# A change to a kernel

A Trainium2 kernel in Tile. Each change is traced through the code before it is run; then its result is given, and at the end why.

## The inputs

From the reference program:

~~~python
D_MODEL = 1024
BATCH = 1
SEQ = 1024
DEPTH = 1
DEC_BATCH = 8
DEC_SEQ = 1
PAST_LEN = 2048
PAGE_SIZE = 128
WINDOW = 128
ATT_BLOCK = 128
HEAD_DIM = 64
N_Q_HEADS = 8
N_KV_HEADS = 2
GQA_GROUP = N_Q_HEADS // N_KV_HEADS
ATT_WIDTH = N_Q_HEADS * HEAD_DIM
KV_WIDTH = N_KV_HEADS * HEAD_DIM
N_BUCKETS = 32
MAX_DISTANCE = WINDOW
M_HEADS = 4
M_DV = (D_MODEL // 2) // M_HEADS
M_DK = M_DV // 2
M_WIDTH = M_HEADS * M_DV
M_QK_WIDTH = M_HEADS * M_DK
MLSTM_CHUNK = 64
D_FF = -(-8 * D_MODEL // (3 * 256)) * 256
N_IN = ATT_WIDTH + 2 * KV_WIDTH + 2 * M_QK_WIDTH + 2 * M_WIDTH + 2 * M_HEADS + 2 * D_MODEL
EPS = 1e-6
NEG = -1e30
kernel_name = 'hybrid_swa_sink_mlstm_decoder_step'
_drawn_inputs = setup_inputs
def setup_inputs(seed: int = 0) -> dict:
    key = jax.random.key(seed)
    ks = jax.random.split(key, 24)
    f32 = jnp.float32
    def nrm(k, shape, scale):
        return scale * jax.random.normal(k, shape, f32)
    win_buf = min(WINDOW, PAST_LEN)
    b_if = jnp.stack([nrm(ks[9], (DEPTH, M_HEADS), 0.1),
                      jnp.linspace(3.0, 6.0, M_HEADS)[None, :] + nrm(ks[10], (DEPTH, M_HEADS), 0.1)], axis=1)
    return {
        'x_prompt': nrm(ks[0], (BATCH, SEQ, D_MODEL), 1.0),
        'x_sample': nrm(ks[1], (DEC_BATCH, DEC_SEQ, D_MODEL), 1.0),
        'cache_k_win': nrm(ks[2], (DEPTH, DEC_BATCH, win_buf, N_KV_HEADS, HEAD_DIM), 1.0),
        'cache_v_win': nrm(ks[3], (DEPTH, DEC_BATCH, win_buf, N_KV_HEADS, HEAD_DIM), 1.0),
        'state_mlstm_C': nrm(ks[4], (DEPTH, DEC_BATCH, M_HEADS, M_DV, M_DK), 0.1),
        'state_mlstm_n': nrm(ks[5], (DEPTH, DEC_BATCH, M_HEADS, M_DK), 0.1),
        'state_mlstm_m': nrm(ks[6], (DEPTH, DEC_BATCH, M_HEADS), 1.0),
        'rel_bias': nrm(ks[7], (N_BUCKETS, N_Q_HEADS), 0.1),
        'w_in': nrm(ks[8], (DEPTH, D_MODEL, N_IN), D_MODEL ** -0.5),
        'b_if': b_if,
        'sinks': nrm(ks[11], (DEPTH, N_Q_HEADS), 0.5),
        'g_attn_norm': 1.0 + nrm(ks[12], (DEPTH, D_MODEL), 0.05),
        'g_head': 1.0 + nrm(ks[13], (DEPTH, M_WIDTH), 0.05),
        'w_att_out': nrm(ks[14], (DEPTH, ATT_WIDTH, D_MODEL), ATT_WIDTH ** -0.5),
        'w_mlstm_out': nrm(ks[15], (DEPTH, M_WIDTH, D_MODEL), M_WIDTH ** -0.5),
        'w_out': nrm(ks[16], (DEPTH, D_MODEL, D_MODEL), D_MODEL ** -0.5),
        'g_ffn_norm': 1.0 + nrm(ks[17], (DEPTH, D_MODEL), 0.05),
        'w_gate': nrm(ks[18], (DEPTH, D_MODEL, D_FF), D_MODEL ** -0.5),
        'w_up': nrm(ks[19], (DEPTH, D_MODEL, D_FF), D_MODEL ** -0.5),
        'w_down': nrm(ks[20], (DEPTH, D_FF, D_MODEL), D_FF ** -0.5),
        'g_final': 1.0 + nrm(ks[21], (D_MODEL,), 0.05),
    }
def setup_inputs(seed=0):
    import zlib
    import numpy as np
    out = dict(_drawn_inputs(seed))
    spreads = {}
    factors = {'rel_bias': 7.089, 'sinks': 8.0, 'g_head': 3.493}
    for name, (base, spread) in spreads.items():
        noise = np.random.default_rng([zlib.crc32(name.encode()), seed]).standard_normal(out[name].shape)
        drawn = base * np.exp(spread * noise) if base else spread * noise
        out[name] = __import__('jax').numpy.asarray(drawn.astype(out[name].dtype))
    for name, factor in factors.items():
        out[name] = (out[name] * factor).astype(out[name].dtype)
    return out
~~~

## The kernel

This version passes the check below. Parts that the changes do not touch are left out, as marked.

~~~python
# ... lines 1 to 3 stand in the diff
import concourse.bass as bass
import concourse.tile as tile
from concourse import mybir
from concourse._compat import with_exitstack
F32 = mybir.dt.float32
F32R = mybir.dt.float32r
BF16 = mybir.dt.bfloat16
AF = mybir.ActivationFunctionType
ALU = mybir.AluOpType
AX = mybir.AxisListType
PSUM = bass.MemoryType.PSUM
DRAM = bass.MemoryType.DRAM
P = 128
D = 1024
NP = 1024
NS = 8
NT = NP + NS
CW = 344
NCH = 3
CHUNKS = (0, 344), (344, 688), (688, 1032)
KD = D // P
NB = NP // P
# ... lines 26 to 34 stand in the diff
MS = (11, 2, 6)
AS = (6, 4, 2, 1, 2, 1)
ROWS = 8
PER_M = 4.85
Z_OFF = [0, 1, 2, 2, 3, 4, 0]
LAST = (4, 5)
WARM = (17, 3, 3, 4)
START = 4
PER_A = 2.7
AHEAD = 1
LEAD = 1
A_OFF = [0, 2, 3]
EVERY = (2, 2)
ET = mybir.EngineType
IN_ORDER = (ET.PE, ET.SP, ET.Pool)
C_Q, C_K, C_V, C_MQ, C_MK, C_MV, C_O, C_I, C_GA, C_GM = (
# ... lines 51 to 73 left out
def decoder_step(ctx, tc, x_prompt, x_sample, cache_k, cache_v, st_c, st_n, st_m, rel_bias, w_in, b_if, sinks,
# ... lines 75 to 81 left out
    hp = early.enter_context(tc.tile_pool(name="hp", bufs=4, side="right"))
# ... lines 83 to 89 left out
    dp = ctx.enter_context(tc.tile_pool(name="dp", bufs=1, space=DRAM))
    def U(name, dt=F32, shape=None):
        return up.tile(shape or [P, NT], dt, tag="u", name=name)
    def T(name, shape, dt=F32):
        return tp.tile(shape, dt, tag="t", name=name)
    def S(name, shape, bufs=None):
        return mp.tile(shape, F32, tag="s_" + name, name=name, **({"bufs": bufs} if bufs else {}))
# ... lines 97 to 102 left out
    def tt(eng, out, a, b, op):
        return eng.tensor_tensor(out=out, in0=a, in1=b, op=op)
# ... lines 105 to 109 left out
    ident, maskT, ones, grp4 = (cst[:, i * 128:(i + 1) * 128] for i in range(4))
# ... lines 111 to 116 left out
    gbc = U("gbc", shape=[P, D])
# ... lines 118 to 122 left out
        for _ in range(n):
            pe.matmul(wps, wz[:, 0:P], wz, start=True, stop=True)
    keep_warm(WARM[0])
    def x_load(t):
        xt = U(f"x{t}", shape=[P, D])
        sp.dma_start(xt[0:rows[t], :], x_tok[t])
        xs.append(xt)
    class Slice:
        def __init__(self, name, nk, srcs, width=P):
            self.name, self.nk, self.srcs, self.width = name, nk, srcs, width
# ... lines 133 to 135 left out
        def load(self):
            self.st = U("ws_" + self.name, shape=[P, 8 * P]) if self.own else wp.tile([P, 8 * P], F32, tag="ws", name="ws_" + self.name)
            for dst, src in self.srcs:
                sp.dma_start(dst(self.view(self.st)), src)
        def parts(self):
            if self.own:
                return [U(n + self.name, F32R, [P, 8 * P]) for n in ("wh_", "wl_")]
            return [wp.tile([P, 8 * P], F32R, tag=n, name=n + "_" + self.name) for n in ("wh", "wl")]
        def split(self):
            hi, lo = self.parts()
            n = self.nk * self.width
            m = 1 if n < 1024 else 2
            for i in range(m):
                ns = slice(i * n // m, (i + 1) * n // m)
                split(hi[:, ns], lo[:, ns], self.st[:, ns])
            self.w = self.view(hi), self.view(lo)
# ... lines 152 to 154 left out
    def gemm(ps, w, rhs, cs, tick=None):
# ... lines 156 to 163 left out
        for k in range(n):
            hh, hl = rhs[k]
            passes = [(w[1], hh), (w[0], hl), (w[0], hh)]
            for i, (a, b) in enumerate(passes):
# ... lines 168 to 170 left out
    def split(hi, lo, src):
        act.activation(hi, src, AF.Copy)
        tt(dve, lo, src, hi.bitcast(F32), ALU.subtract)
    wi = w_in[0]
    def head_slice(base, name):
        return wcols(wi, 0, KD, base, name)
    def q_slice(i):
        def src(kv):
            a = C_Q + kv * 256 + i * 64
            return wi[:, a:a + 64].rearrange("(k p) c -> p k c", p=P)
        return Slice(f"q{i}", KD, [(lambda t: t[:, :, 0:64], src(0)), (lambda t: t[:, :, 64:128], src(1))])
    class GateSlice(Slice):
        def __init__(self):
            Slice.__init__(self, "if", KD, [(whole, wi[:, C_I:C_I + 8].rearrange("(k p) c -> p k c", p=P))], width=8)
        def split(self):
            big, hi = self.parts()
            pool.memset(big.bitcast(F32), 0.0)
            split(hi[:, 0:64], hi[:, 64:128], self.st[:, 0:64])
            big = big.rearrange("p (k c) -> p k c", c=P)
            for q in range(4):
                pool.tensor_copy(big[:, :, 32 * q:32 * q + 4],
                                hi[:, 64 * (q // 2):64 * (q // 2) + 64].rearrange("p (k c) -> p k c", c=8)[:, :, 4 * (q % 2):4 * (q % 2) + 4].bitcast(F32))
            self.w = (big,)
    def att_slice(j):
        def src(kv):
            return w_att[0][kv * 256:kv * 256 + 256, j * P:(j + 1) * P].rearrange("(i d) c -> d i c", d=64)
        return Slice(f"wa{j}", 4, [(lambda t: t[0:64], src(0)), (lambda t: t[64:128], src(1))])
    class Side:
        def __init__(self):
            self.gens = []
        def add(self, *g):
            self.gens.extend(g)
        def step(self, n):
            while n > 0 and self.gens:
# ... lines 205 to 207 left out
                except StopIteration:
                    self.gens.pop(0)
        def drain(self):
            self.step(1 << 30)
    side = Side()
    mark = []
    line = set()
    def main_line(f, *a):
        n = len(nc.cur_bb.bb.instructions)
        f(*a)
        line.update(range(n, len(nc.cur_bb.bb.instructions)))
    class Tile:
        def __init__(self, prods, evac, per=0.0, before=None, pre=None, mm=None, after=None):
            self.prods, self.evac, self.per, self.before, self.pre, self.mm, self.after = prods, evac, per, before, pre, mm, after
    acc = [0.0]
    def start(tiles):
# ... lines 224 to 246 left out
        sl[0].split()
        norm_c(2, v2)
        sl[1].split()
        loads.pop(0).load()
        loads.pop(0).load()
        side.add(skewed([(t,) for t in range(3, NB + 1)], [norm_a, norm_b, norm_t, norm_c], [0, 1, 2, 3]), small_loads())
        return sl, loads, splits
    def run(tiles, jobs, sl, loads, splits):
        last = {}
        for n, (t, c) in enumerate(jobs):
            last[t] = n
        started = set()
        for n, (t, c) in enumerate(jobs):
# ... lines 260 to 267 left out
            def tick():
                acc[0] += rate
                if acc[0] >= 1.0 - 1e-9:
                    acc[0] -= 1.0
                    side.step(1)
            pss = []
            for i, (w, rhs) in enumerate(tile_.prods):
# ... lines 275 to 279 left out
                pss.append(ps)
                if last[t] == n and splits and not w.own:
                    main_line(splits.pop(0).split)
                    if loads:
                        loads.pop(0).load()
            main_line(tile_.evac, c, *pss)
            if tile_.after:
                tile_.after()
            if n + 2 < FIRST and len(sl) > FIRST and not mark:
                sl[n + 2].split()
            if n + 1 == START and not mark:
                mark.append(len(nc.cur_bb.bb.instructions))
    def call(f, *a):
        f(*a)
        yield
    def rstd(v):
        dve.tensor_scalar(v, v, 1.0 / D, EPS, op0=ALU.mult, op1=ALU.add)
        tt(pool, v, v, nhalf[0:v.shape[0], 0:v.shape[1]], ALU.pow)
    hhw = [hp.tile([P, 4, NT], F32R, tag="h", name=f"hh{g}") for g in range(2)]
    hlw = [hp.tile([P, 4, NT], F32R, tag="h", name=f"hl{g}") for g in range(2)]
    h = [(hhw[k // 4][:, k % 4, :], hlw[k // 4][:, k % 4, :]) for k in range(KD)]
    tiles, jobs = [], []
    def norm_a(t):
        n = rows[t]
        ss = S("xss", [P, 1], 4)
        jk = T(f"xq{t}", [P, D], BF16)
        act.activation(jk[0:n, :], xs[t][0:n, :], AF.Square, accum_out=ss[0:n, :])
        rstd(ss[0:n, :])
        xs[t] = (xs[t], ss)
    def norm_b(t, _=None):
# ... lines 310 to 312 left out
    def norm_t(t, _=None):
# ... lines 314 to 316 left out
        for g in range(2):
# ... lines 318 to 321 left out
            vs.append(v)
        return vs
    def norm_c(t, vs):
        ts_ = slice(t * P, t * P + rows[t])
        for g in range(2):
            split(hhw[g][:, :, ts_], hlw[g][:, :, ts_], vs[g])
    gcol = kp.tile([P, 12], F32, name="gcol")
    def gcol_job():
# ... lines 330 to 332 left out
        yield
# ... lines 334 to 336 left out
    ra, rb_, rc, rd_, re_, rw = (U("row" + n) for n in "abcdew")
    igr, lfr, rst, br, mr = ra, rb_, rc, rd_, re_
    def if_evac(c, ps):
        cs = slice(*CHUNKS[c])
        n = cs.stop - cs.start
        t = T(f"ifb{c}", [P, n])
# ... lines 343 to 346 left out
    mq = [U(f"mq{j}") for j in range(2)]
    mk = [U(f"mk{j}") for j in range(2)]
    mv = [U(f"mv{j}") for j in range(4)]
    def gate_rows():
# ... lines 351 to 356 left out
        dve.scalar_tensor_tensor(out=e[q4, :], in0=w1[q4, :], scalar=-1.0, in1=e[q4, :], op0=ALU.add, op1=ALU.subtract)
        act.activation(w1[q4, :], l1[q4, :], AF.Exp, scale=-1.0)
        tt(dve, e[q4, :], e[q4, :], w1[q4, :], ALU.mult)
        tt(dve, l1[q4, :], l1[q4, :], e[q4, :], ALU.subtract)
        dve.scalar_tensor_tensor(out=lfr[0:4, :], in0=z[q4, :], scalar=0.0, in1=l1[q4, :], op0=ALU.min, op1=ALU.subtract)
# ... lines 362 to 370 left out
        tt(dve, bm[h4, 0:NP], br[h4, 0:NP], mr[h4, 0:NP], ALU.subtract)
        tt(dve, rw[h4, 0:NP], igr[h4, 0:NP], br[h4, 0:NP], ALU.subtract)
# ... lines 373 to 395 left out
        yield
# ... lines 397 to 408 left out
        yield d_bm, decc, cols, gs, d_int
# ... lines 410 to 472 left out
        ps = ps_a(f"mu{c}")
# ... lines 474 to 485 left out
    def mlstm_c(c, st):
# ... lines 487 to 491 left out
        sq = S("msq", [P, 4])
# ... lines 493 to 516 left out
    def mlstm_sample():
# ... lines 518 to 532 left out
        dg = dp.tile([2, NS, 4], F32, name="dg")
# ... lines 534 to 551 left out
        t1 = U("st1", shape=[P, 1024])
# ... lines 553 to 557 left out
        for _ in range(MS[0]):
            yield
        w = S("sw", [P, 4], 1)
        main_line(tt, dve, w[:, 0:1], g[:, 2:3], g[:, 1:2], ALU.add)
        tt(dve, w[:, 1:2], w[:, 0:1], g[:, 0:1], ALU.max)
        sp.dma_start(s_m[0].rearrange("b (h o) -> (b h) o", o=1), w[:, 1:2].rearrange("(g u) o -> g u o", u=4)[:, 0, :])
        tt(dve, w[:, 0:1], w[:, 0:1], w[:, 1:2], ALU.subtract)
        tt(dve, w[:, 2:3], g[:, 0:1], w[:, 1:2], ALU.subtract)
        dve.tensor_scalar(w[:, 3:4], w[:, 1:2], -1.0, None, op0=ALU.mult)
        act.activation(w, w, AF.Exp)
        main_line(lambda: dve.tensor_scalar(k, k, w[:, 2:3], None, op0=ALU.mult))
        dve.scalar_tensor_tensor(out=n0, in0=n0, scalar=w[:, 0:1], in1=k, op0=ALU.mult, op1=ALU.add)
        sp.dma_start(s_n[0].rearrange("b h d -> (b h) d"), n0.rearrange("(g u) d -> g u d", u=4)[:, 0, :])
        yield
        num = S("snum", [P, 32], 1)
        b3 = [P, 16, 64]
        for i in range(2):
            t3 = t1.rearrange("p (v d) -> p v d", d=64)
            c3 = cs[i].rearrange("p (v d) -> p v d", d=64)
            tt(dve, t3, v[:, 16 * i:16 * i + 16].unsqueeze(2).to_broadcast(b3), k.unsqueeze(1).to_broadcast(b3), ALU.mult)
            dve.scalar_tensor_tensor(out=cs[i], in0=cs[i], scalar=w[:, 0:1], in1=t1, op0=ALU.mult, op1=ALU.add)
            sp.dma_start(so[:, i * 1024:(i + 1) * 1024], cs[i])
            yield
            tt(dve, t3, c3, q.unsqueeze(1).to_broadcast(b3), ALU.mult)
            dve.tensor_reduce(num[:, 16 * i:16 * i + 16], t3, axis=AX.X, op=ALU.add)
            yield
        den = S("sden", [P, 2], 1)
        qn = S("sqn", [P, 64], 1)
# ... lines 586 to 591 left out
        act.activation(v, num, AF.Square, accum_out=den[:, 1:2])
        for _ in range(MS[1]):
            yield
        ps = ps_t("sps")
# ... lines 596 to 599 left out
        hr = T("shr", [NS, 512])
# ... lines 601 to 603 left out
        for _ in range(MS[2]):
            yield
# ... lines 606 to 610 left out
    qT = [U(f"q{i}") for i in range(4)]
    kT = U("kT")
    vT = U("vT")
    biasp = [U(f"bias{kv}", shape=[P, 4, 256]) for kv in range(2)]
# ... lines 615 to 621 left out
    samp = S("sn", [P, 64], 1), S("sg", [P, 3], 1)
    def small_loads():
# ... lines 624 to 626 left out
        oh = T("oh", [33, 512])
        pool.dma_start(oh, c1)
        rows_in.append(oh)
# ... lines 630 to 638 left out
        yield
    def bias_tables():
# ... lines 641 to 644 left out
        ps = ps_t("bt")
        pe.matmul(ps[0:8, 0:384], rb, oh[:, 0:384], start=True, stop=True)
        trow = T("trow", [8, 384])
# ... lines 648 to 655 left out
        yield
# ... lines 657 to 660 left out
    vtok = U("vtok", shape=[P, NB, P])
    ka, kl = [], []
    def k_parts():
        ka.extend(U(f"ka{kv}", F32R) for kv in range(2))
        kl.extend(U(f"kl{kv}", F32R) for kv in range(2))
        t = slice(0, NP)
        for kv in range(2):
            src = slice(64 * kv, 64 * kv + 64)
            for o in range(2):
                act.activation(ka[kv][64 * o:64 * o + 64, t], kT[src, t], AF.Copy)
            for o in range(2):
                tt(dve, kl[kv][64 * o:64 * o + 64, t], kT[src, t], ka[kv][src, t].bitcast(F32), ALU.subtract)
    def v_tokens():
# ... lines 674 to 680 left out
        ps = ps_a("kt")
        pe.transpose(ps[:, 0:P], kT[:, NP - P:NP], ident)
        o = T("co", [P, P])
# ... lines 684 to 686 left out
    def q_parts(i, bp):
        z = T(f"az{i}_{bp}", [P, 2, 256], F32R)
        for kv in range(2):
            hs, ls = (slice(64 * o, 64 * o + 64) for o in (kv, 1 - kv))
            q = qT[i][hs, 2 * bp * P:(2 * bp + 2) * P]
            act.activation(z[hs, kv], q, AF.Copy)
            tt(dve, z[ls, kv], q, z[hs, kv].bitcast(F32), ALU.subtract)
        zq[i, bp] = z
    def attn_a(i, bp):
        prs = [T(f"ap{i}_{bp}_{kv}", [P, 2, 256]) for kv in range(2)]
        z = zq.pop((i, bp))
        pr = lambda n, nk: prs[n // 2][:, n % 2, 0:nk]
        mx = S("amx", [P, 4], 3)
# ... lines 700 to 716 left out
        nm = S("anm", [P, 4], 3)
        hv = lambda t: t.rearrange("p (kv i) -> p kv i", i=4)[:, :, i:i + 1].to_broadcast([P, 2, 2])
        v2 = lambda t: t.rearrange("p (kv u) -> p kv u", u=2)
        dve.scalar_tensor_tensor(out=v2(nm), in0=v2(mx), scalar=-1.0, in1=hv(nsink), op0=ALU.mult, op1=ALU.min)
        sm = S("asm", [P, 4], 3)
        es = S("aes", [P, 4], 3)
        tt(dve, v2(es), hv(sink), v2(nm), ALU.add)
        act.activation(es, es, AF.Exp)
        for n in range(4):
            nk = nks[n % 2]
            act.activation(pr(n, nk), pr(n, nk), AF.Exp, bias=nm[:, n:n + 1], accum_out=sm[:, n:n + 1])
# ... lines 728 to 733 left out
    def attn_c(i, bp, st):
        prs, nks = st
        pTs = []
        for u in range(2):
# ... lines 738 to 743 left out
            pT = T(f"apt{i}_{bp}_{u}", [P, 512])
# ... lines 745 to 750 left out
            pTs.append(pT)
# ... lines 752 to 764 left out
    def skewed(units, stages, offs):
        st = {}
        for t in range(len(units) + max(offs)):
            for o, f in zip(offs, stages):
                if 0 <= t - o < len(units):
                    u = units[t - o]
                    st[u] = f(*u, st[u]) if u in st else f(*u)
                    yield
    def among(main, sub, every):
        n = 0
        for _ in main:
# ... lines 776 to 778 left out
            yield
        yield from sub
    def attn_sample():
        sc = slice(NP, NT)
        ks = U("ks", shape=[P, NS, P])
        vs = U("vs", shape=[P, NS, P])
        sp.dma_start(ks[1:P, :, :], cache_k[0, :, 1:P].rearrange("b j k d -> j b (k d)"))
        sp.dma_start(vs[1:P, :, :], cache_v[0, :, 1:P].rearrange("b j k d -> j b (k d)"))
        ps = ps_t("snew")
        pe.transpose(ps[0:NS, 0:P], kT[:, sc], ident)
        pe.transpose(ps[0:NS, P:2 * P], vT[:, sc], ident)
        new = T("snewt", [NS, 2 * P])
        act.copy(new, ps[0:NS, 0:2 * P])
        pool.dma_start(ks[0:1, :, :], new[:, 0:P])
        pool.dma_start(vs[0:1, :, :], new[:, P:2 * P])
        for dst, src, o in ((s_kw, cache_k, 0), (s_vw, cache_v, P)):
            pool.dma_start(dst[0, :, 0:P - 1], src[0, :, 1:P])
            pool.dma_start(dst[0, :, P - 1].rearrange("b k d -> b (k d)"), new[:, o:o + P])
        for _ in range(AS[0]):
            yield
        kst = U("kst", shape=[P, NS, P])
        for g in range(2):
            ps = ps_t(f"kst{g}")
            for j in range(4):
                pe.transpose(ps[:, j * P:(j + 1) * P], ks[:, 4 * g + j, :], ident)
            act.copy(kst[:, 4 * g:4 * g + 4, :], ps.rearrange("p (b d) -> p b d", d=P))
        for _ in range(AS[1]):
            yield
        qb = S("qb", [P, NS, 8], 1)
# ... lines 808 to 811 left out
        for _ in range(AS[2]):
            yield
        ps = ps_t("ssT")
        for b in range(NS):
            pe.matmul(ps[:, 8 * b:8 * b + 8], kst[:, b, :], qb[:, b, :], start=True, stop=True)
        sT = S("sT", [P, 64], 1)
        act.copy(sT, ps[:, 0:64])
        for _ in range(AS[3]):
            yield
        ps = ps_t("ss")
        pe.transpose(ps[0:64, 0:P], sT, ident)
        pr = S("spr", [64, P], 1)
        c = S("sc4", [64, 4], 1)
# ... lines 825 to 827 left out
        tt(dve, c[:, 2:3], sinks_s, c[:, 0:1], ALU.subtract)
# ... lines 829 to 834 left out
        for _ in range(AS[4]):
            yield
        ps = ps_t("spt")
        pe.transpose(ps[:, 0:64], pr, ident[0:64, 0:64])
        pT = S("spT", [P, 64], 1)
        act.copy(pT, ps[:, 0:64])
        for _ in range(AS[5]):
            yield
        ps = ps_t("spv")
# ... lines 844 to 849 left out
    def w1(base, name):
        return wcols(wi, 0, KD, base, name)
    def plain(sl, dst, scale, per, before=None):
        def evac(c, ps):
            a, b = CHUNKS[c]
            act.activation(dst[:, a:b], ps[:, 0:b - a], AF.Copy, scale=scale)
        tiles.append(Tile([(sl, h)], evac, per, before))
    rows_out = []
    def rows_job():
        g = gate_rows()
        next(g)
        for _ in range(ROWS):
            yield
        main_line(lambda: rows_out.extend(next(g)))
        for c in range(AHEAD):
            ahead[c] = mlstm_z(c)
        yield
    tiles.append(Tile([(GateSlice(), h)], if_evac, 3))
    plain(w1(C_MQ, "mq0"), mq[0], 1.0, 5)
    plain(w1(C_MQ + P, "mq1"), mq[1], 1.0, 5)
    plain(w1(C_MK, "mk0"), mk[0], 0.125, 5)
    plain(w1(C_MK + P, "mk1"), mk[1], 0.125, 1.5, lambda: side.add(gcol_job(), bias_tables(), rows_job()))
    for j in range(4):
        plain(w1(C_MV + j * P, f"mv{j}"), mv[j], 1.0, 1)
    def mlstm_start():
        main = skewed([(c,) for c in range(NB)], [mlstm_z, mlstm_a, mlstm_b, mlstm_u, mlstm_c, mlstm_d, mlstm_w], Z_OFF)
        side.add(among(main, mlstm_sample(), EVERY[0]), call(mlstm_state_out), call(k_parts), *[call(q_parts, 0, n) for n in range(LEAD)])
    def attn_start():
        side.drain()
        v_tokens()
        main = skewed([(i, bp) for i in range(4) for bp in range(4)], [attn_a, attn_c, attn_d], A_OFF)
        side.add(among(main, attn_sample(), EVERY[1]))
# ... lines 882 to 888 left out
    def o_tile(j):
        def before():
            zo[j] = U(f"zo{j}")
# ... lines 892 to 902 left out
    tiles.extend(o_tile(j) for j in range(4))
    ym, ya, mixm, mixed = [], [], [None] * KD, []
    def pair_split(dst, src, gate=False):
        def pre(c):
            if c == 0:
                dst.extend((U(f"{src[0].name[:2]}h{j}", F32R), U(f"{src[0].name[:2]}l{j}", F32R)) for j in range(4))
            cs = slice(c * CW, (c + 1) * CW)
            for j in range(4):
                if gate and c:
                    main_line(lambda: act.activation(zo[j][:, cs], zo[j][:, cs], AF.Sigmoid))
                    head_gate(j, cs)
                split(dst[j][0][:, cs], dst[j][1][:, cs], src[j][:, cs])
        return pre
    def gm_tile(j):
        def before():
            mixm[j] = U(f"mixm{j}")
            if j == 0:
                side.drain()
        def evac(c, ps, ps2):
            cs = slice(c * CW, (c + 1) * CW)
            sg = S("sg1", [P, CW], 2)
            act.activation(sg, ps[:, 0:CW], AF.Sigmoid)
            tt(dve, mixm[j][:, cs], ps2[:, 0:CW], sg, ALU.mult)
        return Tile([(w1(C_GM + j * P, f"gm{j}"), h), (wcols(w_ml[0], 0, 4, j * P, f"wm{j}"), ym)], evac, 0, before, pair_split(ym, hm, True) if j == 0 else None)
    tiles.extend(gm_tile(j) for j in range(KD))
    def ga_tile(j):
        def before():
            if j == KD - 1:
                xr_load(0)
                xr_load(1)
        def evac(c, ps, ps2):
            cs = slice(c * CW, (c + 1) * CW)
            sg = S("sg1", [P, CW], 2)
# ... lines 936 to 941 stand in the diff
    XG = {}
    mixed = {}
    xr = {}
    ssq = {}
    pools = {}
    def V(name, dt=F32, shape=None):
        return pools["vp"].tile(shape or [P, 4, HB], dt, tag="v", name=name)
    def ps_d(name):
        return pools["pd"].tile([P, 2, 512], F32, tag="d", name=name)
    def cols_of(s, th):
        return slice(th * HT + s * HB, th * HT + (s + 1) * HB)
    def xr_load(q):
        cols_ = slice(q * 256, (q + 1) * 256)
        for i in range(0, NB, 2):
            t = T(f"xr{i}_{q}", [P, 2, 256])
            sp.dma_start(t, x_prompt[0, i * P:(i + 2) * P, cols_].rearrange("(u p) d -> p u d", p=P))
            xr[q, i], xr[q, i + 1] = t[:, 0], t[:, 1]
        t = T(f"xr{NB}_{q}", [P, 256])
# ... lines 960 to 962 left out
    def residual():
        for k in range(KD):
            if k % 4 == 0:
                for s in range(2):
                    for th in range(2):
                        X[s, th, k // 4] = U(f"x1_{s}{th}{k // 4}", shape=[P, 4, HB])
            q, o = k // 2, k % 2 * P
            for b0, pieces in PIECES:
                tps = ps_t(f"xr{b0}_{k}")
                for j in range(4):
                    pe.transpose(tps[:, j * P:(j + 1) * P], xr[q, b0 + j][:, o:o + P], ident)
                for c, a, b in pieces:
                    act.copy(X[c % 2, c // 2, k // 4][:, k % 4, a - c * HB:b - c * HB], tps[:, a - b0 * P:b - b0 * P])
                yield
            tps = ps_t(f"xr{NB}_{k}")
            pe.transpose(tps[:, 0:NS], xr[q, NB][0:NS, o:o + P], ident[0:NS, 0:NS])
            act.copy(X[1, 1, k // 4][:, k % 4, HB - NS:HB], tps[:, 0:NS])
# ... lines 980 to 1004 stand in the diff
        def before():
            if s == 0 and j == 0:
                wo_start()
# ... lines 1008 to 1020 stand in the diff
        def mm(w_, tick):
            ps = ps_d(f"wo{s}_{j}")
            for th in range(2):
                for k in range(KD):
                    hi, lo = (mixed[n, s, th, k // 4][:, k % 4, :] for n in "hl")
                    for i, (a, b) in enumerate(((w_.w[1], hi), (w_.w[0], lo), (w_.w[0], hi))):
                        pe.matmul(ps[:, th, 0:HB], a[:, k, :], b, start=(k == 0 and i == 0), stop=(k == KD - 1 and i == 2))
                    if k % 2:
# ... lines 1029 to 1049 stand in the diff
            for k in range(4):
                sp.dma_start(d_x1[4 * kh + k][:, cols_of(s, th)], X[s, th, kh][:, k, :])
    tiles.extend(wo_tile(s, j) for s in range(2) for j in range(KD))
    TB = {}
    BLK = ((0, P), (P, P), (2 * P, 2))
    def rr_sums(s, out):
        ps = ps_t(f"rs{s}")
# ... lines 1057 to 1063 stand in the diff
            dve.tensor_scalar(v(r, q)[:, :, sl], v(ps, q)[:, :, sl], 1.0 / D, EPS, op0=ALU.mult, op1=ALU.add)
        tt(pool, r, r, nhalf6, ALU.pow)
        out.append(r)
    def rr_diag(s, th, r):
        dg = T(f"dg{s}{th}", [P, HB])
        for i, (o, n) in enumerate(BLK):
            dve.tensor_scalar(dg[0:n, o:o + n], ident[0:n, 0:n], r[0:n, 3 * th + i:3 * th + i + 1], None, op0=ALU.mult)
        return dg
    def rr_rows(s, th, dg):
        ps = ps_t(f"rr{s}{th}")
        for o, n in BLK:
            pe.matmul(ps[:, o:o + n], ones[0:n, :], dg[0:n, o:o + n], start=True, stop=True)
        return ps
    nhalf6 = kp.tile([P, 6], F32, name="nhalf6")
    dve.memset(nhalf6, -0.5)
# ... lines 1079 to 1112 stand in the diff
        yield
        yield
        yield
        rows_ = []
# ... lines 1117 to 1128 stand in the diff
    sums = {}
    def raw_load(m):
        r = []
        for w, n in ((w_gate, "g"), (w_up, "u")):
            src = w[0][:, m * P:(m + 1) * P].rearrange("(k p) c -> p k c", p=P)
            t = wp.tile([P, 8 * P], F32, tag="ws", name=f"ra{n}{m}") if m % 2 else U(f"ra{n}{m}", shape=[P, 8 * P])
            v = t.rearrange("p (k c) -> p k c", c=P)
            sp.dma_start(v, src)
            r.append(t)
        raws[m] = r
    def op_tile(m, n):
        nm = f"op{n}_{m}"
        if n in (0, 2):
            return wp.tile([P, 8 * P], F32R, tag="wh", name=nm)
# ... lines 1143 to 1175 stand in the diff
    def visit(m, sets, hooks, uu=None):
        s0, s1 = sets[0], sets[-1] + 1
        n2 = s1 - s0
        if uu is None:
            uu = U(f"uu{m}", shape=[P, 2, 2, HB])
        box = {}
        def small(name):
            return T(f"{name}{m}_{s0}", [P, n2, HB])
        def view(t):
            return t[:, s0:s1, 0:HB]
        def product(n, bank, first, last):
            if bank not in box:
                box[bank] = ps_d(f"{bank}{m}_{s0}")
            ps = box[bank]
            o = opsA[m, n]
            for s in sets:
                hi, lo = TB[s, n]
                for k in range(4):
                    for i, (a, b) in enumerate(((o[:, 1, k], hi), (o[:, 0, k], lo), (o[:, 0, k], hi))):
                        pe.matmul(ps[:, s, 0:HB], a, b[:, k, :], start=(first and k == 0 and i == 0), stop=(k == 3 and i == 2), skip_group_check=not first)
# ... lines 1196 to 1204 left out
        def e3():
            box["V"] = small("V")
            tt(dve, box["V"], view(box["c"]), box["U2"], ALU.add)
        def e4():
            tt(dve, uu[:, 1, s0:s1], view(box["d"]), box["V"], ALU.add)
        def e5():
            s2 = box["s2"] = small("s2")
            tt(dve, s2, view(box["e"]), box["V"], ALU.add)
            act.activation(s2, s2, AF.Silu)
        def e6():
            u1, u2 = uu[:, 0, s0:s1], uu[:, 1, s0:s1]
            tt(dve, u1, view(box["d"]), box["U2"], ALU.add)
            tt(dve, u2, u2, box["s2"], ALU.mult)
            tt(dve, u1, u1, box["s1"], ALU.mult)
        steps = ((0, "a", True, False, e0), (1, "b", True, True, e1), (2, "a", False, True, e2), (3, "c", True, True, e3),
                 (4, "d", True, False, e4), (5, "e", True, True, e5), (6, "d", False, True, e6))
        for i, (n, bank, first, last, ev) in enumerate(steps):
            product(n, bank, first, last)
            for hk in hooks.get(i, ()):
# ... lines 1224 to 1234 stand in the diff
        else:
            kept[m] = hi, lo
    def ahead_hooks(m):
        hk = {}
        if m:
            add_hooks(hk, 0, lambda: main_line(prep, m, (6,)))
        if m + 2 < NM:
            add_hooks(hk, 1, lambda: raw_load(m + 2))
        if m + 1 < NM:
            for i in range(1, 7):
                add_hooks(hk, i, lambda i=i: main_line(prep, m + 1, (i - 1,)))
        return hk
    def add_hooks(h, i, *f):
        h[i] = h.get(i, []) + list(f)
# ... lines 1249 to 1272 stand in the diff
                add_hooks(hk, 4, lambda: main_line(down_q[0].split))
                add_hooks(hk, 5, lambda: main_line(down_q[1].split))
# ... lines 1275 to 1281 stand in the diff
        m0, nm = PARTS[p]
        if m0 + i in kept:
            acs[p][i] = kept[m0 + i]
            return
        mk = (lambda n: V(n, F32R, [P, NT])) if i < 4 else (lambda n: U(n, F32R))
        t = []
        for q in range(2):
            t.append(mk(f"a{'hl'[q]}{m0 + i}"))
            sp.dma_start(t[q].bitcast(F32), d_u[m0 + i][q])
        acs[p][i] = tuple(t)
    def x1_load(j):
        x1[j] = U(f"x1_{j}")
        sp.dma_start(x1[j], d_x1[j])
    def down_tile(p, j):
        m0, nm = PARTS[p]
        def before():
            if p == 0 and j == 0:
                for i in range(4, nm):
                    u_load(0, i)
            if p == 0 and j + 2 < KD:
                x1_load(j + 2)
            if p + 1 < len(PARTS) and 1 <= j <= PARTS[p + 1][1]:
# ... lines 1304 to 1307 left out
        return Tile([(wcols(w_down[0], m0 * P, nm, j * P, f"wd{m0}_{j}"), acs[p])], evac, 0, before)
    downs = [down_tile(p, j) for p in range(len(PARTS) - 1) for j in range(KD)]
    tail = [wcols(w_down[0], PARTS[-1][0] * P, PARTS[-1][1], g * 512, f"wl{g}", 512) for g in range(2)]
    down_q = [t.prods[0][0] for t in downs] + tail
    jobs.extend((t, c) for c in range(NCH) for t in range(FIRST))
    jobs.extend((t, c) for t in range(FIRST, len(tiles)) for c in range(1 if tiles[t].mm else NCH))
# ... lines 1314 to 1321 left out
    gf = U("gf", shape=[P, D])
# ... lines 1323 to 1325 left out
    def fin_half(t, g):
        n = rows[t]
        if g == 0:
            fin[t] = U(f"yo{t}", shape=[P, D]), S("fss", [P, 3], 3), [], len(fin)
        ot, ss, pss, pos = fin[t]
        ps = (ps_a, ps_t)[pos % 2](f"yt{t}_{g}")
# ... lines 1332 to 1334 left out
        act.activation(ot[0:n, g * 512:(g + 1) * 512], ps[0:n, :], AF.Square, accum_out=ss[0:n, g:g + 1])
        pss.append(ps)
# ... lines 1337 to 1341 left out
    def fin_out(t):
# ... lines 1343 to 1346 left out
        act.activation(ot[0:n, 512:D], pss[1][0:n, :], AF.Copy, scale=ss[0:n, 2:3])
# ... lines 1348 to 1354 left out
    def fin_last(t):
# ... lines 1356 to 1359 left out
        act.activation(ot[0:n, 512:D], ot[0:n, 512:D], AF.Copy, scale=ss[0:n, 2:3])
# ... lines 1361 to 1363 left out
    def fin_late():
        if late:
            fin_out(late.pop())
    def finish(toks):
        for t in toks:
            fin_half(t, 0)
            yield
# ... lines 1371 to 1373 left out
            late.append(t)
            yield
    def fl_job(j, a, wid):
        cs = slice(a, a + wid)
        hi, lo = tail[j // 4].w
        js = slice((j % 4) * P, (j % 4 + 1) * P)
        ps = ps_g(f"fl{j}_{a}")
        gemm(ps, (hi[:, :, js], lo[:, :, js]), acs[len(PARTS) - 1], cs)
        tt(dve, x1[j][:, cs], ps[:, 0:wid], x1[j][:, cs], ALU.add)
    def fl_tail():
        for a, wid, toks in ((0, 512, (0, 1, 2, 3)), (768, 264, (8, 6, 7)), (512, 256, LAST)):
            for j in range(KD):
                fl_job(j, a, wid)
                if a == 512 and j == 5:
                    side.drain()
                elif a == 512 and j > 5:
                    fin_half(toks[j - 6], 0)
                else:
                    side.step(1)
            if a != 512:
                side.add(finish(toks))
        fin_late()
        main_line(last_rows, *toks)
# ... lines 1397 to 1408 left out
    side.drain()
    order = {}
    for n, i in enumerate(nc.cur_bb.bb.instructions):
# ... lines 1412 to 1424 left out
def kernel(**inputs):
    import numpy as _np
    import concourse.bacc as _bacc
    import concourse.tile as _tile
    from concourse import mybir as _mybir
    from concourse.bass_utils import run_bass_kernel_spmd as _run
# ... lines 1431 to 1434 left out
    for name in _INS:
        a = _np.ascontiguousarray(inputs[name])
        arrays[f"in_{name}_dram"] = a
        args.append(nc.dram_tensor(f"in_{name}_dram", a.shape, _mybir.dt.from_np(a.dtype), kind="ExternalInput").ap())
    for i, (shape, dtype) in enumerate(_OUTS):
        dt = _mybir.dt.from_np(_np.dtype(dtype))
        args.append(nc.dram_tensor(f"out_{i}_dram", shape, dt, kind="ExternalOutput").ap())
# ... lines 1442 to 1445 left out
~~~

## The check

Each version is built for the chip and then run in the instruction-level simulator with its race detector on. The run must end, and the outputs must be finite and agree with the reference within bounds. A version can fail by a data race, a semaphore race, a deadlock, NaN or inf, wrong values, a read of memory that it has not written, or a refusal by the build. The simulator fills memory that was never written with NaN and refuses most reads of bytes that still belong to an earlier tile. Tile gives a tile its slot at its first write; tiles of one tag take their slots in the order in which the code first writes them, while other ready work may be reordered; a deadlock over slots is found when the kernel is built.

## Change 1, to the kernel above

~~~diff
--- before.py
+++ after.py
@@ -1,3 +1,4 @@
+import itertools
 import math
 from contextlib import ExitStack
 import numpy as np
@@ -26,9 +27,9 @@
 DFF = 2816
 NEG = -1e30
 EPS = 1e-6
-PARTS = ((16, 6), (0, 5), (5, 5), (10, 4), (14, 2))
+PARTS = ((14, 6), (0, 5), (5, 5), (10, 4), (20, 2))
 NM = DFF // P
-EARLY_OPS = {4: (4, 6), 6: (0, 1, 5), 7: (2, 3)}
+EARLY_OPS = {2: (4, 6), 3: (5,), 6: (0, 1), 7: (2, 3)}
 HB = 258
 HT = NT // 2
 FIRST = 4
@@ -936,6 +937,8 @@
             act.activation(sg, ps[:, 0:CW], AF.Sigmoid)
             tt(dve, sg, ps2[:, 0:CW], sg, ALU.mult)
             tt(dve, mixm[j][:, cs], mixm[j][:, cs], sg, ALU.add)
+            if j == KD - 1 and c < 2:
+                mix_split(0, 0, range(KD - 1) if c == 0 else [KD - 1])
         return Tile([(w1(C_GA + j * P, f"ga{j}"), h), (att_slice(j), ya)], evac, 0, before, pair_split(ya, yat) if j == 0 else None)
     tiles.extend(ga_tile(j) for j in range(KD))
     X = {}
@@ -980,25 +983,29 @@
             if k in (1, 3):
                 xr_load(q + 2)
             yield
-    def mix_split(s):
+    def mix_split(s, th, ks):
         for kh in range(2):
-            for th in range(2):
-                for n in "hl":
-                    mixed[n, s, th, kh] = V(f"m{n}{s}{th}{kh}", F32R)
+            for n in "hl":
+                if (n, s, th, kh) not in mixed:
+                    nm = f"m{n}{s}{th}{kh}"
+                    mixed[n, s, th, kh] = U(nm, F32R, [P, 4, HB]) if (s, th) == (0, 0) else V(nm, F32R)
+        for k in ks:
+            hi, lo = (mixed[n, s, th, k // 4][:, k % 4, :] for n in "hl")
+            split(hi, lo, mixm[k][:, cols_of(s, th)])
+    def mix_rest():
         for th in range(2):
-            for k in range(KD):
-                hi, lo = (mixed[n, s, th, k // 4][:, k % 4, :] for n in "hl")
-                split(hi, lo, mixm[k][:, cols_of(s, th)])
-            yield
+            for k in range(0, KD, 4):
+                mix_split(1, th, range(k, k + 4))
+                yield
     d_x1 = [dp.tile([P, NT], F32, name=f"d_x1_{j}") for j in range(KD)]
     def wo_start():
         early.close()
         banks.close()
         pools["vp"] = ctx.enter_context(tc.tile_pool(name="vp", bufs=16, side="right", reuse_waits="tile"))
         pools["pd"] = stage3.enter_context(tc.tile_pool(name="pd", bufs=3, space=PSUM, reuse_waits="tile"))
-        for _ in mix_split(0):
-            pass
-        side.add(residual(), mix_split(1))
+        main_line(mix_split, 0, 1, range(KD))
+        res = residual()
+        side.add(itertools.islice(res, 6), mix_rest(), res)
     stage3 = ExitStack()
     def wo_tile(s, j):
         w = wcols(w_out[0], 0, KD, j * P, f"wo{s}_{j}")
@@ -1008,13 +1015,14 @@
                 side.step(2)
             if s == 1 and j == 0:
                 side.drain()
+            if s == 1 and j == 1:
                 side.add(norm2(0))
             if j == 0:
                 ssq[s] = T(f"ssq{s}", [P, 2, HB])
             if j % 4 == 0:
                 for th in range(2):
                     XG[s, th, j // 4] = U(f"xg{s}{th}{j // 4}", shape=[P, 4, HB])
-            if s == 1 and j == 2:
+            if s == 0 and j == 7:
                 raw_load(0)
             if s == 1 and j == 6:
                 raw_load(1)
@@ -1029,21 +1037,24 @@
                         tick()
             return ps
         def evac(c, ps):
+            sq = []
             for th in range(2):
                 x = X[s, th, j // 4][:, j % 4, :]
                 tt(dve, x, ps[:, th, 0:HB], x, ALU.add)
+                sq.append(ssq[s][:, th] if j == 0 else T(f"sq{s}{j}{th}", [P, HB]))
+                act.activation(sq[th], x, AF.Square)
                 act.activation(XG[s, th, j // 4][:, j % 4, :], x, AF.Copy, scale=gcol[:, j:j + 1])
-                if j == 0:
-                    act.activation(ssq[s][:, th], x, AF.Square)
-                else:
-                    sq = T(f"sq{s}{j}{th}", [P, HB])
-                    act.activation(sq, x, AF.Square)
-                    tt(dve, ssq[s][:, th], ssq[s][:, th], sq, ALU.add)
+            if j == KD - 1:
+                ssq[s] = ssq[s], sq
+            elif j:
+                for th in range(2):
+                    tt(dve, ssq[s][:, th], ssq[s][:, th], sq[th], ALU.add)
         def after():
             if j % 4 == 3 and (s, j) != (1, KD - 1):
                 x1_store(s, j // 4)
             if s == 1 and j in EARLY_OPS:
                 main_line(prep, 0, EARLY_OPS[j])
+                main_line(prep_rest)
         return Tile([(w, [None] * KD)], evac, 6, before, None, mm, after)
     def x1_store(s, kh):
         for th in range(2):
@@ -1057,7 +1068,9 @@
         r = S("rrs", [P, 6], 2)
         for th in range(2):
             for i, (o, n) in enumerate(BLK):
-                pe.matmul(ps[0:n, 3 * th + i:3 * th + i + 1], ssq[s][:, th, o:o + n], ones[:, 0:1], start=True, stop=True)
+                sums_, last_ = ssq[s]
+                for q, t in enumerate((sums_[:, th], last_[th])):
+                    pe.matmul(ps[0:n, 3 * th + i:3 * th + i + 1], t[:, o:o + n], ones[:, 0:1], start=(q == 0), stop=(q == 1))
         dve.memset(r, 1.0)
         v = lambda t, n: t[0:n, 0:6].rearrange("p (a b) -> p a b", b=3)
         for sl, q in ((slice(0, 2), P), (slice(2, 3), 2)):
@@ -1079,34 +1092,29 @@
     def f_gen(s, th, kh, ps):
         x = XG[s, th, kh]
         tt(dve, x, x, ps[:, 0:HB].unsqueeze(1).to_broadcast([P, 4, HB]), ALU.mult)
-    def t_split(s, n, src):
-        mk = V if n < 4 else (lambda a, dt: U(a, dt, [P, 4, HB]))
-        hi, lo = mk(f"Th{n}_{s}", F32R), mk(f"Tl{n}_{s}", F32R)
-        split(hi, lo, src)
-        TB[s, n] = hi, lo
-    def t_gen(s):
-        b11, b12, b21, b22 = XG[s, 0, 0], XG[s, 1, 0], XG[s, 0, 1], XG[s, 1, 1]
-        t2 = []
-        def j0():
-            t_split(s, 0, b11)
-        def j1():
-            tt(dve, b11, b12, b11, ALU.subtract)
-            t2.append(U(f"t2_{s}", shape=[P, 4, HB]))
-            tt(dve, t2[0], b22, b11, ALU.subtract)
-            t_split(s, 1, t2[0])
-        def j2():
-            t_split(s, 2, b21)
-        def j3():
-            t_split(s, 3, b11)
-        def j4():
-            tt(dve, b12, b22, b12, ALU.subtract)
-            t_split(s, 4, b12)
-        def j5():
-            t_split(s, 5, b22)
-        def j6():
-            tt(dve, b21, b21, t2[0], ALU.subtract)
-            t_split(s, 6, b21)
-        return j0, j1, j2, j3, j4, j5, j6
+    class Blocks:
+        def __init__(self, s):
+            self.s = s
+            self.b11, self.b12, self.b21, self.b22 = XG[s, 0, 0], XG[s, 1, 0], XG[s, 0, 1], XG[s, 1, 1]
+        def t1(self):
+            tt(dve, self.b11, self.b12, self.b11, ALU.subtract)
+        def t2(self):
+            self.t2_ = U(f"t2_{self.s}", shape=[P, 4, HB])
+            tt(dve, self.t2_, self.b22, self.b11, ALU.subtract)
+        def t3(self):
+            tt(dve, self.b12, self.b22, self.b12, ALU.subtract)
+        def t4(self):
+            tt(dve, self.b21, self.b21, self.t2_, ALU.subtract)
+        def src(self, n):
+            return (self.b11, None, self.b21, self.b11, self.b12, self.b22, self.b21)[n] if n != 1 else self.t2_
+        def hi(self, n):
+            mk = V if n < 4 else (lambda a, dt: U(a, dt, [P, 4, HB]))
+            t = mk(f"Th{n}_{self.s}", F32R)
+            TB[self.s, n] = t, mk(f"Tl{n}_{self.s}", F32R)
+            act.activation(t, self.src(n), AF.Copy)
+        def lo(self, n):
+            hi, lo = TB[self.s, n]
+            tt(dve, lo, self.src(n), hi.bitcast(F32), ALU.subtract)
     def norm2(s):
         r = []
         rr_sums(s, r)
@@ -1117,12 +1125,14 @@
         for th in range(2):
             rows_.append(rr_rows(s, th, rr_diag(s, th, r[0])))
             yield
-        for kh in range(2):
-            for th in range(2):
-                f_gen(s, th, kh, rows_[th])
-            yield
-        for g in t_gen(s):
-            g()
+        B = Blocks(s)
+        f = lambda th, kh: f_gen(s, th, kh, rows_[th])
+        for steps in ((lambda: f(0, 0), lambda: B.hi(0), lambda: f(1, 0)), (lambda: B.lo(0), B.t1, lambda: B.hi(3)),
+                      (lambda: f(1, 1), B.t2, lambda: B.hi(1)), (lambda: f(0, 1), lambda: B.hi(2), lambda: B.lo(3)),
+                      (lambda: B.lo(1), B.t3, lambda: B.hi(4)), (lambda: B.lo(2), B.t4, lambda: B.hi(5)),
+                      (lambda: B.lo(4), lambda: B.hi(6)), (lambda: B.lo(5), lambda: B.lo(6))):
+            for g in steps:
+                g()
             yield
     raws = {}
     opsA = {}
@@ -1143,33 +1153,31 @@
         if n in (1, 3):
             return wp.tile([P, 8 * P], F32R, tag="wl", name=nm)
         return U(nm, F32R, [P, 8 * P])
+    pend = []
+    def weight_sum(m, i):
+        if (m, i) not in sums:
+            g, u = raws[m]
+            a11, a12, a21, a22 = g[:, 0:512], g[:, 512:1024], u[:, 0:512], u[:, 512:1024]
+            a, b, op = {1: (lambda: a21, lambda: a22, ALU.add), 2: (lambda: weight_sum(m, 1), lambda: a11, ALU.subtract),
+                        3: (lambda: a11, lambda: a21, ALU.subtract), 4: (lambda: a12, lambda: weight_sum(m, 2), ALU.subtract)}[i]
+            a, b = a(), b()
+            sums[m, i] = T(f"S{i}_{m}", [P, 512])
+            tt(dve, sums[m, i], a, b, op)
+        return sums[m, i]
+    def prep_rest():
+        while pend:
+            lo, src, hi = pend.pop(0)
+            tt(dve, lo, src, hi.bitcast(F32), ALU.subtract)
     def prep(m, ns):
         g, u = raws[m]
-        a11, a12, a21, a22 = g[:, 0:512], g[:, 512:1024], u[:, 0:512], u[:, 512:1024]
         for n in ns:
-            def new(i):
-                sums[m, i] = T(f"S{i}_{m}", [P, 512])
-                return sums[m, i]
-            if n == 0:
-                src = a11
-            elif n == 1:
-                tt(dve, new(1), a21, a22, ALU.add)
-                src = new(2)
-                tt(dve, src, sums[m, 1], a11, ALU.subtract)
-            elif n == 2:
-                src = a12
-            elif n == 3:
-                src = sums[m, 1]
-            elif n == 4:
-                src = new(3)
-                tt(dve, src, a11, a21, ALU.subtract)
-            elif n == 5:
-                src = new(4)
-                tt(dve, src, a12, sums[m, 2], ALU.subtract)
-            else:
-                src = a22
+            src = (g[:, 0:512], None, g[:, 512:1024], None, None, None, u[:, 512:1024])[n]
+            if src is None:
+                src = weight_sum(m, {1: 2, 3: 1, 4: 3, 5: 4}[n])
             o = op_tile(m, n)
-            split(o[:, 0:512], o[:, 512:1024], src)
+            act.activation(o[:, 0:512], src, AF.Copy)
+            prep_rest()
+            pend.append((o[:, 512:1024], src, o[:, 0:512]))
             opsA[m, n] = o.rearrange("p (q k c) -> p q k c", q=2, c=P)
     d_u = {m: dp.tile([2, P, NT], F32, name=f"d_u{m}") for m in range(NM - 2)}
     kept = {}
@@ -1224,11 +1232,14 @@
                 hk()
             main_line(ev)
         return uu
-    def u_out(m, uu):
+    def u_hi(m, uu):
         flat = uu.rearrange("p a b c -> p (a b c)")
         hi = U(f"uh{m}", F32R)
-        lo = flat.bitcast(F32R) if m in d_u else U(f"ul{m}", F32R)
-        main_line(split, hi, lo, flat)
+        kept[m] = hi, flat.bitcast(F32R) if m in d_u else U(f"ul{m}", F32R), flat
+        main_line(lambda: act.activation(hi, flat, AF.Copy))
+    def u_lo(m):
+        hi, lo, flat = kept.pop(m)
+        main_line(tt, dve, lo, flat, hi.bitcast(F32), ALU.subtract)
         if m in d_u:
             pool.dma_start(d_u[m][0], hi.bitcast(F32))
             pool.dma_start(d_u[m][1], lo.bitcast(F32))
@@ -1249,24 +1260,31 @@
     def ffn_up():
         side.drain()
         r, dg, rows_ = [], [], []
-        tg = t_gen(1)
+        B = Blocks(1)
         hk = {}
-        add_hooks(hk, 0, lambda: main_line(rr_sums, 1, r))
-        add_hooks(hk, 2, lambda: main_line(lambda: dg.extend(rr_diag(1, th, r[0]) for th in range(2))), lambda: x1_store(1, 1))
-        add_hooks(hk, 3, lambda: rows_.extend(rr_rows(1, th, dg[th]) for th in range(2)), lambda: main_line(f_gen, 1, 0, 0, rows_[0]))
-        add_hooks(hk, 4, lambda: main_line(tg[0]), lambda: main_line(f_gen, 1, 1, 0, rows_[1]), lambda: main_line(f_gen, 1, 1, 1, rows_[1]))
-        add_hooks(hk, 5, lambda: main_line(tg[1]), lambda: main_line(f_gen, 1, 0, 1, rows_[0]))
-        add_hooks(hk, 6, lambda: main_line(tg[2]), lambda: main_line(tg[3]))
+        def hook(i, *f):
+            add_hooks(hk, i, *(lambda g=g: main_line(g) for g in f))
+        f = lambda th, kh: f_gen(1, th, kh, rows_[th])
+        hook(0, lambda: rr_sums(1, r))
+        hook(1, lambda: dg.extend(rr_diag(1, th, r[0]) for th in range(2)), lambda: x1_store(1, 1))
+        hook(2, lambda: rows_.extend(rr_rows(1, th, dg[th]) for th in range(2)), lambda: f(0, 0), lambda: B.hi(0), lambda: f(1, 0),
+             lambda: B.lo(0))
+        hook(3, B.t1, lambda: f(1, 1))
+        hook(4, B.t2, lambda: B.hi(1), lambda: f(0, 1), lambda: B.hi(2))
+        hook(5, lambda: B.lo(1), lambda: B.hi(3), B.t3)
+        hook(6, lambda: B.lo(2), lambda: B.hi(4), lambda: B.lo(3))
         uu = visit(0, (0,), hk)
         hk = {}
-        for i in range(3):
-            add_hooks(hk, i, lambda i=i: main_line(tg[4 + i]))
+        hook(0, lambda: B.lo(4), lambda: B.hi(5))
+        hook(1, B.t4, lambda: B.hi(6), lambda: B.lo(5))
+        hook(2, lambda: B.lo(6))
         for i, f in ahead_hooks(0).items():
             add_hooks(hk, i, *f)
         visit(0, (1,), hk, uu)
         for m in range(1, NM):
             hk = ahead_hooks(m)
-            add_hooks(hk, 0, lambda: u_out(m - 1, uu))
+            add_hooks(hk, 0, lambda: u_hi(m - 1, uu))
+            add_hooks(hk, 1, lambda: u_lo(m - 1))
             if m == NM - 1:
                 add_hooks(hk, 1, lambda: u_load(0, 0), lambda: down_q[0].load(), lambda: down_q[1].load(), lambda: u_load(0, 1))
                 add_hooks(hk, 3, lambda: u_load(0, 2), lambda: u_load(0, 3))
@@ -1275,7 +1293,9 @@
                 add_hooks(hk, 6, lambda: x1_load(0), lambda: down_q[2].load(), lambda: down_q[3].load(), lambda: x1_load(1))
             nxt = visit(m, (0, 1), hk)
             uu = nxt
-        u_out(NM - 1, uu)
+        main_line(prep_rest)
+        u_hi(NM - 1, uu)
+        u_lo(NM - 1)
     acs = [[None] * nm for _, nm in PARTS]
     x1 = [None] * KD
     def u_load(p, i):
~~~

### Trace

**Step 1. Hunks in order.**
- `import itertools`.
- `PARTS` becomes (14,6),(0,5),(5,5),(10,4),(20,2), and `EARLY_OPS` starts at j=2.
- The `ga_tile` evac calls `mix_split(0, 0, ...)` at j=7, c<2.
- `mix_split(s, th, ks)`: the four (0,0) tiles move to tag "u". `mix_rest` makes four yields.
- `wo_start` queues `islice(res, 6)`, `mix_rest()`, `res`.
- `wo_tile`: `norm2(0)` is added at s=1 j=1, `raw_load(0)` at s=0 j=7. The square sums defer the last term, and `main_line(prep_rest)` follows each early prep.
- `rr_sums` becomes two-matmul groups in one PSUM bank.
- `t_gen` becomes `Blocks`, and `norm2` has new steps.
- `prep`: `weight_sum`, and a `pend` list that defers the low half.
- `u_out` becomes `u_hi` and `u_lo`, with `kept` as carrier.
- `ffn_up` hooks are rearranged, and `main_line(prep_rest)` is added after the loop.

**Step 2. Does the early mix split read finished columns?** `cols_of(0,0)` is 0:258, and chunk 0 covers 0:344. At c=0 it takes k=0..6, whose tiles are complete. At c=1 it takes k=7, whose columns 0:344 were written in the c=0 evac. The `not in mixed` guard keeps the tiles across the two calls. The remaining (0,1) half is written by `main_line(mix_split, 0, 1, range(KD))` ahead of the first `mm`. Closed.

**Step 3. Does `residual` stay ahead of `evac`?** It yields three times per k, so six steps cover k=0 and 1. `wo_start` is followed by `side.step(2)`, and the tile's `per` is 6. The rate formula is left out. Taking six steps per tile, j=0 ends at step 8 (k=0,1 ready). Steps 7 to 10 are `mix_rest`, j=1 ends at 14 and j=2 at 20, which is 16 residual steps where 9 are needed. `islice` stops without consuming a seventh item. The s=1 splits are complete at the s=1 j=0 drain.

**Step 4. Square sums.** At j=0 both halves are written straight into `ssq[s]`. For j=1..6 `sq[th]` is added, and at j=7 `ssq[s] = ssq[s], sq`. `rr_sums` unpacks the pair and issues start on q=0, stop on q=1, each column's group closed before the next opens. The Trainium skill, on PSUM, says `first_mm` clears bits of the bank's quadrants and not data, so finished columns keep their sums and q=1 adds onto the bit just set. Both operands are SBUF F32. No fault here.

**Step 5. `Blocks` in `norm2`.** b11 is scaled, hi0, lo0, then t1 overwrites b11 and hi3 reads it. t2 follows `f(1,1)`; b21 is scaled, then hi2. t3 overwrites b12 after t1 used it. lo2 precedes t4, which changes b21, and hi6 and lo6 follow. Every source is intact between its hi and its lo.

**Step 6. The same for s=1 in `ffn_up`.** Hook 2 does `f(0,0)`, hi0, `f(1,0)`, lo0. Hook 3 does t1 and `f(1,1)`. Hook 4 does t2, hi1, `f(0,1)`, hi2. Hook 5 does lo1, hi3, t3. Hook 6 does lo2, hi4, lo3. In the second visit lo4 comes at hook 0 and product 4 comes later; t4, hi6 and lo5 at hook 1 and lo6 at hook 2 precede products 5 and 6. The name `f` is rebound by `for i, f in ahead_hooks(0).items()` only after the first visit has run its lambdas.

**Step 7. `kept` and the new `PARTS`.** `d_u` holds 0..19. Part 0 (14..19) now loads all from DRAM; 20 and 21 stay in U tiles for the tail. For m=20, `u_hi` at hook 0 stores a triple and `u_lo` at hook 1 pops it and puts back a pair, ahead of `u_load(0, 0)`, which asks for 14. Shapes and weight rows follow `m0`, so the reordered sum is the same sum.

**Step 8. `weight_sum`.** S1=a21+a22, S2=S1-a11, S3=a11-a21, S4=a12-S2, as before. Op 5 at j=3 builds S1 and S2, reused at j=6 and 7. The bufs of tags "t" and "u" are left out, so a total cannot be formed.

**Step 9. Who writes the low half of each operand, and when?** `prep` writes the high half, calls `prep_rest()` for the previous entry, then `pend.append((o[:, 512:1024], src, o[:, 0:512]))`. The newest entry's low half is therefore written only by the next `prep` or by an explicit `prep_rest`.
- First trip, m=0: `main_line(prep_rest)` follows each early prep, so all seven are complete.
- m=1: ops 0..5 are prepared at hooks 1..6 of the second m=0 visit. Op 5 is pending and is flushed by `prep(1, (6,))` at hook 0 of visit 1. Op 6 is then pending and is flushed by `prep(2, (0,))` at hook 1, before product 6.
- Middle, m=10: the same. `raw_load(12)` stands before that flush at hook 1, but it writes new tiles, and block 10's raw tile keeps its slot until its last reader, that DVE read, which does not depend on the reload.
- Last, m=21: hook 0 runs `prep(21, (6,))`, which flushes op 5 and leaves op 6 in `pend`. In `ahead_hooks`, `if m + 1 < NM` is 22 < 22, false, so no prep follows.

**Step 10. Does another hook of visit 21 flush it?** The added hooks are `u_lo`, `u_load`, `down_q` loads, `down_q[0].split`, `down_q[1].split` and `x1_load`. `Slice.split` calls the helper `split`, which never touches `pend`. The next flush is `main_line(prep_rest)`, after `visit(m, (0, 1), hk)` has returned.

**Step 11. The read.** Step (6, "d", False, True, e6) of visit 21 calls `product(6, ...)`, whose first pass takes `o[:, 1, k]`, elements 512..1023 of `op6_21`. At that point only 0..511 have been written, by `act.activation(o[:, 0:512], src, AF.Copy)`. The write traced later becomes a successor of this read, not a producer, so no semaphore can repair the order. The tile comes from the much-reused tag "u", so the bytes are an earlier tile's or never written.

**Step 12. Forecast.** The builds of steps 2 to 8 show no certain fault, with slot room unprovable from the printed lines. The fault of step 11 occurs on every schedule: TensorE reads the low half of the last block's seventh operand before its only write. The simulator refuses such bytes at the read, before NaN or wrong values could reach an output. The expected first failure is an unwritten or stale read.

Verdict before the run: it reads memory that it has not written, or goes out of bounds (chance of passing: 3 in 100).

### Result

The version read memory that it had not written, or went out of bounds.

~~~text
RuntimeError: Attempt to read data for sbuf tensor op6_21_12616 (id: 1155) accessed memory that's potentially conflicting with
  - uh19_12396 (line 93, id: 1138)
~~~

## Trying a fix

Steps 9 to 11 found this fault. `op6_21` is operand 6 of block 21, read by product 6 before its deferred low half; `uh19`, created at line 93, is the earlier "u" tile whose bytes the message says it meets. The ids only number the two tiles.

~~~diff
--- before.py
+++ after.py
@@ -1255,4 +1255,6 @@
             for i in range(1, 7):
                 add_hooks(hk, i, lambda i=i: main_line(prep, m + 1, (i - 1,)))
+        else:
+            add_hooks(hk, 1, lambda: main_line(prep_rest))
         return hk
     def add_hooks(h, i, *f):
~~~

Visit 21 now flushes `pend` at hook 1, where every earlier visit flushes it through the next block's prep. The low half is written before product 6 and before the `down_q` loads. The later flush finds an empty list. No tile is added, so space and slot order stay the same. What remains is a second fault in the down projections or wrong values that the stopped run could not show. Chance of passing: 85 in 100.

The patched version passed the check.

The pass confirms that the missing flush was the fault and that no second one lay behind it in the check; the patched version was not run on a chip. The patch cures it and keeps the deferral. The forecast's "every earlier visit" is too wide: for block 0, `main_line(prep_rest)` in `wo_tile` flushes operand 6. The flush after the loop is now empty, and no other printed place needs mending.

## Why change 1 failed

The rule comes from the code and the check: a matmul operand's bytes must be written, in traced order, before the matmul reads them, and a later traced write is ordered behind the read. Before the change `split(o[:, 0:512], o[:, 512:1024], src)` wrote both halves in one call.

By the code a chip would be harmed too: TensorE would multiply leftover bytes as the low half and give wrong values (not run).

The trace in hindsight. The forecast was right, by the right cause. Steps 9 to 11 decided it, and they hold: the list of pending entries run to the last block, the search of that visit's other hooks, and the first pass of the product. The result settles what step 11 left open between an earlier tile's bytes and unwritten ones: they were an earlier tile's. The list of added hooks in step 10 leaves out `u_hi`, which does not touch `pend` either. Step 3 rested on left-out lines: its three yields per k need the length of `PIECES`, and its six steps per tile the rate formula. Step 8 left the slot totals open; the patched version, which adds only a flush, shows that the "t" and "u" tags have room.

To carry over. When a change defers part of a tile's write to the next call of the same routine, run the final trip and find the flush that precedes the last tile's first read, since a guard that ends the calls also ends the flushing.
